# A change to a kernel

A Trainium2 kernel in Tile for eight cores. Each change is traced through the code before it is run; then its result is given, and at the end why.

## The inputs

From the reference program:

~~~python
D_MODEL = 2048
BATCH = 1
SEQ = 256
DEPTH = 1
CHUNK = 64
Q_BLOCK = 128
MIX_WIDTH = D_MODEL
DIFF_HEADS = 4
DIFF_QK_DIM = 128
DIFF_V_DIM = 2 * DIFF_QK_DIM
DIFF_WIDTH = DIFF_HEADS * DIFF_V_DIM
GMLP_CHUNK = 128
GMLP_GROUPS = 8
GMLP_GROUP_DIM = 128
GMLP_WIDTH = GMLP_GROUPS * GMLP_GROUP_DIM
IN_DIM = 3 * DIFF_HEADS * 2 * DIFF_QK_DIM // 2 * 2 // 2 * 1 + 0
IN_DIM = 2 * (DIFF_HEADS * 2 * DIFF_QK_DIM) + DIFF_WIDTH + 2 * GMLP_WIDTH
NUM_BUCKETS = 32
MAX_DISTANCE = 128
FFN_HIDDEN = ((8 * D_MODEL // 3 + 255) // 256) * 256
PLE_DIM = 256
EPS = 1e-6
NEG_INF = -1e30
N_META = 16
POOL_WIDTH = D_MODEL
POOL_WINDOWS = (2, 4, 8, 16)
N_POOL_GROUPS = len(POOL_WINDOWS)
POOL_GROUP = POOL_WIDTH // N_POOL_GROUPS
CONV_WIDTH = D_MODEL
CONV_K = 3
N_BRANCHES = 2
FFN_HIDDEN_2 = ((8 * D_MODEL // 3 + 255) // 256) * 256
IN_PROJ_WIDTH = POOL_WIDTH + 3 * CONV_WIDTH + N_BRANCHES * D_MODEL
_drawn_inputs = setup_float32
def setup_float32(seed=0):
    out = dict(first_inputs(seed))
    for name, value in second_inputs(seed + 1).items():
        if name != "x":
            out[name + "_2"] = value
    return out
def setup_float32(seed=0):
    import zlib
    import numpy as np
    out = dict(_drawn_inputs(seed))
    spreads = {}
    factors = {'lambda_k1': 2.957,
     'lambda_q2': 2.884,
     'gmlp_ln_b': 7.168,
     'norm_mix_g_2': 2.977,
     'b_gate_2': 8.0,
     'pool_scale_2': 30.933,
     'norm_ffn_g_2': 14.984,
     'norm_final_g_2': 7.719}
    for name, (base, spread) in spreads.items():
        noise = np.random.default_rng([zlib.crc32(name.encode()), seed]).standard_normal(out[name].shape)
        drawn = base * np.exp(spread * noise) if base else spread * noise
        out[name] = __import__('jax').numpy.asarray(drawn.astype(out[name].dtype))
    for name, factor in factors.items():
        out[name] = (out[name] * factor).astype(out[name].dtype)
    return out
def setup_inputs():
    return {k: jnp.asarray(v).astype(jnp.bfloat16) for k, v in setup_float32(0).items()}
~~~

## The kernel

This version passes the check below. Parts that the changes do not touch are left out, as marked.

~~~python
import heapq
import numpy as np
import concourse.bass as bass
import concourse.tile as tile
from concourse import mybir
BF = mybir.dt.bfloat16
F32 = mybir.dt.float32
I32 = mybir.dt.int32
ALU = mybir.AluOpType
ACT = mybir.ActivationFunctionType
AX = mybir.AxisListType
GROUPS = [list(range(8))]
EPS = 1e-6
SCALE = 128 ** -0.5
NEG = -1e30
D = 2048
HID = 704
SLOT = 3072
W8 = ("core_a", "core_b", "hbm")
def input_shard_spec():
    return {
        "w_out": (None, None, W8),
# ... lines 23 to 39 left out
def _bucket_onehot():
    first = [0, 1, 2, 3, 4, 5, 6, 7, 8, 12, 16, 23, 32, 46, 64, 91]
    table = np.zeros((32, 384), np.float32)
    for i in range(383):
        delta = i - 255
        n = abs(delta)
        b = max(k for k in range(16) if n >= first[k])
        table[b + (16 if delta > 0 else 0), i] = 1.0
    return table
def _core_table():
    t = np.zeros((8, 128, 8), np.float32)
    for r in range(8):
        g = r // 2
        t[r, :, 0] = 1.0 if r < 4 else 0.0
        t[r, :, 1] = 0.0 if r < 4 else 1.0
        t[r, :, 2] = 1.0 if g >= 1 else 0.0
        t[r, :, 3] = 1.0 if g >= 2 else 0.0
        t[r, :, 4] = 1.0 if g >= 3 else 0.0
        t[r, :, 5] = 1.0 / (2, 4, 8, 16)[g]
        t[r, :, 6] = 0.8 if r < 4 else 0.0
    return t
V_LAM = 0
V_SUB = 4
V_FFN = 8
V_MIX = 16
V_FFN2 = 18
V_PSC = 20
V_FG = 22
V_CW = 24
V_BGA = 30
V_BGB = 32
def kernel(tc: tile.TileContext, ins: dict, outs: list) -> None:
    nc = tc.nc
    V, S, P, T, G = nc.vector, nc.scalar, nc.gpsimd, nc.tensor, nc.sync
    out = outs[0]
    from contextlib import ExitStack
    with ExitStack() as stack:
        cp = stack.enter_context(tc.tile_pool(name="const", bufs=1))
        wp = stack.enter_context(tc.tile_pool(name="wts", bufs=18))
        evp = stack.enter_context(tc.tile_pool(name="ev", bufs=4))
        sp = stack.enter_context(tc.tile_pool(name="act", bufs=2))
        tp = stack.enter_context(tc.tile_pool(name="tmp", bufs=2))
        pm = stack.enter_context(tc.tile_pool(name="pm", bufs=6, space=bass.MemoryType.PSUM))
        ps = stack.enter_context(tc.tile_pool(name="ps", bufs=2, space=bass.MemoryType.PSUM))
        dp = stack.enter_context(tc.tile_pool(name="dram", bufs=1, space=bass.MemoryType.DRAM))
# ... lines 85 to 99 left out
        def wdma(dst, src):
            i = G.dma_start(out=dst, in_=src)
            if hold[0] is not None:
                tc.add_manual_dep(
# ... lines 104 to 110 left out
            if len(wdmas) >= w:
                tc.add_manual_dep(
# ... lines 113 to 125 left out
        def run_due():
            if clk[2]:
                return
            clk[2] = True
            while due and due[0][0] <= clk[0]:
                resume(heapq.heappop(due)[2])
            clk[2] = False
        def cmm(o, w_, x_, **kw):
            T.matmul(o, w_, x_, **kw)
            if not idle[0]:
                n = 1
                for d in x_.shape[1:]:
                    n *= d
                clk[0] += max(n / 1950.0, 0.16)
        def resume(g):
            try:
                d = next(g)
            except StopIteration:
                return
            clk[3] += 1
            heapq.heappush(due, (clk[0] + d, clk[3], g))
        dv = [0.0]
        def use(c):
            dv[0] = max(dv[0], clk[0]) + c
            return dv[0] - clk[0]
        def spawn(g):
            clk[3] += 1
            heapq.heappush(due, (clk[0], clk[3], g))
            run_due()
        def flush():
            clk[0] += clk[1]
            clk[1] = 0.0
            run_due()
# ... lines 159 to 171 left out
        def until(t):
            flush()
            idle[0] = True
            while due and due[0][0] <= t:
                clk[0] = max(clk[0], due[0][0])
                run_due()
            idle[0] = False
            clk[0] = max(clk[0], t)
        def mm(o, w_, x_, **kw):
            lastmm[0] = T.matmul(o, w_, x_, **kw)
            n = 1
            for d in x_.shape[1:]:
                n *= d
            clk[1] += n / 1950.0
            if not clk[2] and clk[1] > 0.35:
                flush()
        def slot():
            return wp.tile([128, SLOT], BF, name="w", tag="w")
# ... lines 190 to 195 left out
        ones_w = cp.tile([128, 256], BF, name="ones_w")
        V.memset(ones_w[:], 1.0)
        def warm(n):
            p_ = ps.tile([128, 256], F32, name="wup", tag="ps")
            for _ in range(n):
                T.matmul(p_[:, :], ones_w[:, 0:128], ones_w[:], start=True, stop=True)
# ... lines 202 to 205 left out
        identf = cp.tile([128, 128], F32, name="identf")
        S.dma_start(out=identf[:], in_=ident_d[:, :])
        g1r = cp.tile([16, 128], BF, name="g1r")
# ... lines 209 to 213 left out
        vecA = cp.tile([16, 128], BF, name="vecA")
        vecB = cp.tile([64, 128], BF, name="vecB")
        V.memset(vecA[:], 0.0)
        V.memset(vecB[:], 0.0)
        def pdma(after=None, **kw):
            i = P.dma_start(**kw)
            if after is not None:
                tc.add_manual_dep(
                    i.ins,
                    wdmas[after].ins.name,
                    mybir.DependencyInfo(mybir.DependencyClass.Sync, mybir.DependencyReason.DATA),
                    reason="stream order",
                )
        def vload(t, row, n, src, after=None):
            pdma(after, out=t[row : row + n, :], in_=src.rearrange("(n c) -> n c", c=128))
        rbc = cp.tile([32, 1], BF, name="rbc")
# ... lines 230 to 257 left out
        ctab = cp.tile([128, 8], F32, name="ctab")
# ... lines 259 to 277 left out
        gbs = cp.tile([1, 256], BF, name="gbs")
# ... lines 279 to 283 left out
        negr = cp.tile([1, 128], BF, name="negr")
        V.memset(negr[:], 0.0)
        V.memset(negr[:, 0:64], NEG)
        ones_b = cp.tile([128, 1], BF, name="ones_b")
        V.memset(ones_b[:], 1.0)
        ones_f = cp.tile([128, 128], F32, name="ones_f")
        V.memset(ones_f[:], 1.0)
        identb = cp.tile([128, 128], BF, name="identb")
        V.tensor_copy(identb[:], identf[:])
        def rsq(dst, v, parts=128):
            y = tp.tile([128, 2], F32, name="rsq_y")
            m = tp.tile([128, 2], F32, name="rsq_m")
            y0, y1 = y[:parts, 0:1], y[:parts, 1:2]
            m0, m1 = m[:parts, 0:1], m[:parts, 1:2]
            V.tensor_scalar(y0.bitcast(I32), v.bitcast(I32), -0.5, float(0x5F3759DF), op0=ALU.mult, op1=ALU.add)
            yield 0.2
            V.scalar_tensor_tensor(m0, v, y0, y0, op0=ALU.mult, op1=ALU.mult)
            yield 0.25
            V.scalar_tensor_tensor(y1, m0, 3.0, y0, op0=ALU.subtract, op1=ALU.mult)
            yield 0.2
            V.scalar_tensor_tensor(m1, v, y1, y1, op0=ALU.mult, op1=ALU.mult)
            yield 0.25
            V.scalar_tensor_tensor(dst, m1, 12.0, y1, op0=ALU.subtract, op1=ALU.mult)
            yield 0.2
        RD = D ** 0.5 / 16.0
        pg = ps.tile([128, 16], BF, name="pg", tag="ps")
        T.transpose(pg[:, :], g1r[:, :], identb[:16, :16])
        g1 = cp.tile([128, 16], F32, name="g1")
        V.tensor_copy(g1[:], pg[:, :])
        rxc, rxb, xdg = [None, None], [None, None], [None, None]
        def x_chain(h):
            sx = tp.tile([128, 2], F32, name="sx")
            sq = tp.tile([128, 2048], BF, name="sqx", tag="sq", bufs=1)
# ... lines 317 to 319 left out
            v = tp.tile([128, 1], F32, name="vx")
            V.scalar_tensor_tensor(v[:], sx[:, 0:1], D * EPS, sx[:, 1:2], op0=ALU.add, op1=ALU.add)
            r0 = tp.tile([128, 1], F32, name="r0")
            yield 0.2
            yield from rsq(r0[:], v[:])
            r = cp.tile([128, 1], F32, name=f"rxc{h}")
            V.tensor_scalar(r[:], r0[:], RD, None, op0=ALU.mult)
            rxc[h] = r
            dg = tp.tile([128, 128], F32, name="dg", bufs=2)
            V.tensor_scalar(dg[:], identf[:], r[:, 0:1], None, op0=ALU.mult)
            xdg[h] = dg
        def x_spread(h):
            p_ = ps.tile([128, 128], F32, name="prb", tag="ps")
            T.matmul(p_[:, :], ones_f[:], xdg[h][:], start=True, stop=True)
            rb = cp.tile([128, 128], F32, name=f"rxb{h}")
            V.tensor_copy(rb[:], p_[:, :])
            rxb[h] = rb
            done.add(("x", h))
        def x_transpose(h):
            for q in range(4):
                if q < 2:
                    pt = ps.tile([128, 4, 128], BF, name="pt", tag="ps")
                else:
                    pt = pm.tile([128, 4, 128], BF, name="ptm", tag="pm")
# ... lines 344 to 356 left out
        pq = [pm.tile([128, 4, 128], F32, name="pq", tag="pm") for h in range(2)]
        pv_ = [pm.tile([128, 256], F32, name="pvn", tag="pm") for h in range(2)]
# ... lines 359 to 378 left out
        bdram = dp.tile([128 * 384], BF, name="bdram")
        bias = cp.tile([128, 256], BF, name="bias")
        vtA = cp.tile([128, 16], F32, name="vtA")
        neglam = cp.tile([128, 1], F32, name="lam")
        sub = cp.tile([128, 2], F32, name="sub")
        wst = cp.tile([128, 2, 128], BF, name="wst")
        hT = [cp.tile([128, 2, 128], F32, name=f"hT{h}") for h in range(2)]
        lnbm = early[:, 2304:2560]
        lngm = cp.tile([128, 256], BF, name="lngm")
        gbm = cp.tile([1, 256], BF, name="gbm")
        def bias_chain():
            V.tensor_copy(rbb, rbc[:, 0:1].to_broadcast([32, 128]))
            yield 1.3
            pb = pm.tile([128, 384], F32, name="pb", tag="pm")
# ... lines 393 to 402 left out
        def vecs_chain():
            pvA = ps.tile([128, 16], BF, name="pvA", tag="ps")
            T.transpose(pvA[:, :], vecA[:, :], identb[:16, :16])
            V.tensor_copy(vtA[:], pvA[:, :])
            prod = tp.tile([128, 2], F32, name="prod", bufs=1)
# ... lines 408 to 411 left out
            pl = ps.tile([128, 2], F32, name="pl", tag="ps")
            T.matmul(pl[:, :], ones_f[:], prod[:], start=True, stop=True)
            el = tp.tile([128, 2], F32, name="el", bufs=1)
# ... lines 415 to 419 left out
        def gmlp_setup_chain():
            pt = ps.tile([128, 2, 128], BF, name="pt", tag="ps")
            for j in range(2):
                T.transpose(pt[:, j, :], wsn[:, j, :], identb[:])
            V.tensor_copy(wst[:], pt[:, :, :])
            V.memset(wst[64:128, :, 0:64], 0.0)
            V.tensor_scalar(lngm[:], lngB, ctab[:, 1:2], 1.0 / 16.0, op0=ALU.mult, op1=ALU.mult)
            V.tensor_scalar(lnbm, lnb, ctab[:, 1:2], None, op0=ALU.mult)
            V.tensor_scalar(gbm[:], gbs[:], ctab[0:1, 1:2], None, op0=ALU.mult)
            yield 0.0
        turns = [0, 0]
        def turn(h):
            turns[h] += 1
            return f"s{h}{turns[h] % 2}"
        def gather(dst, src, h, stream=None):
            with tc.collective(
                replica_groups=GROUPS, shared_outs=[dst], sems=1, stream=stream or turn(h)
            ) as cc:
                inc = cc.remote_dma_broadcast_einops(
                    dst, src, remote_sem=cc.sems[0], repeat="R p f -> S p R f"
                )
                cc.wait_inc(cc.sems[0], inc, acquire=[dst])
        def all2all(dst, src, h):
            with tc.collective(
                replica_groups=GROUPS, shared_outs=[dst], sems=1, stream=turn(h)
            ) as cc:
                inc = cc.remote_dma_broadcast_einops(
                    dst, src, remote_sem=cc.sems[0], rearrange="R p S f -> S p R f"
                )
                cc.wait_inc(cc.sems[0], inc, acquire=[dst])
        EVW = 292
        def ev_tile(w):
            t = evp.tile([128, 8, EVW], BF, name="ev", tag="ev")
            return t[:, :, :].rearrange("p a b -> p (a b)")[:, : 8 * w].rearrange("p (a b) -> p a b", a=8)
        def kview(ev, w=128):
            return ev[:, :, : 2 * w].rearrange("p r (j t) -> p r j t", j=2)
        def put_ss(src, col, hx):
            sq = tp.tile([128, 2, 128], BF, name="sqh")
            S.activation(sq[:], hx[:, :, :], ACT.Square)
            def rest(eps=D * EPS / 8):
                p_ = ps.tile([128, 1], F32, name="pss", tag="ps")
                for j in range(2):
                    T.matmul(p_[:, :], sq[:, j, :], ones_b[:], start=(j == 0), stop=(j == 1))
                return V.tensor_scalar(src[:, col : col + 1], p_[:, :], eps, None, op0=ALU.add)
            return rest
        def get_r(ev, col, r):
            ss = tp.tile([128, 1], F32, name="ssr")
            V.tensor_reduce(ss[:], ev[:, :, col : col + 1], axis=AX.XY, op=ALU.add)
            yield 0.2
            yield from rsq(r, ss[:])
        def diag(ev, col):
            r = tp.tile([128, 1], F32, name="rr")
            yield from get_r(ev, col, r[:])
            dg = tp.tile([128, 128], F32, name="dg", bufs=2)
            V.tensor_scalar(dg[:], identf[:], r[:, 0:1], RD, op0=ALU.mult, op1=ALU.mult)
            return dg
        def spread(dg):
            p_ = ps.tile([128, 128], F32, name="prb", tag="ps")
            T.matmul(p_[:, :], ones_f[:], dg[:], start=True, stop=True)
            rb = sp.tile([128, 144], F32, name="rb")
            V.tensor_copy(rb[:, 0:128], p_[:, :])
            return rb
# ... lines 482 to 497 left out
        def load_rows(name):
            src = ins[name]
            if len(src.shape) == 3:
                src = src.rearrange("o k n -> (o k) n")
            views = []
            for c in range(6):
                m = 128 if c < 5 else 64
                w = slot()
                for a in range(2):
                    wdma(w[:m, a * 1024 : (a + 1) * 1024], src[c * 128 : c * 128 + m, a * 1024 : (a + 1) * 1024])
                views.append(w[:m, :D])
            return views
        def glu_load(wv, a, b):
            wdma(wv[:, :, 0:HID], a)
            G.dma_start(out=wv[:, :, HID : HID + 64], in_=b[:, :, 640:HID])
            wdma(wv[:, :, HID + 64 : 2 * HID], b[:, :, 0:640])
        def glu_tile(w, j, s_):
            o_ = j * 128 + s_ * (HID + 64)
            return w[:, o_ : o_ + 128]
# ... lines 517 to 535 left out
                    w = slot()
                    wv = f1v[c] = w[:, : 4 * HID].rearrange("p (k n) -> p k n", k=2)
                    wdma(wv[:, :, 0:HID], w1[:, ks, :])
                    G.dma_start(out=wv[:, :, HID : HID + 64], in_=w3[:, ks, 640:HID])
                else:
                    wv = f1v[c]
                    wdma(wv[:, :, HID + 64 : 2 * HID], w3[:, ks, 0:640])
                    f1.extend(wv[:, j, :] for j in range(2))
        f1_load(range(6))
        metan = late[0:16, :D]
        metao = cp.tile([16, 256], BF, name="metao")
        pn = late[:, 2048:2560].rearrange("p (h d) -> p h d", h=2)
        gfin = cp.tile([128, 256], BF, name="gfin")
        vtB = cp.tile([128, 64], F32, name="vtB")
        hb = cp.tile([128, 4], F32, name="hb")
        hps = cp.tile([128, 2], F32, name="hps")
        metaT = cp.tile([128, 2, 16], BF, name="metaT")
        pT = cp.tile([128, 2, 256], BF, name="pT")
        cdg = cp.tile([128, 6, 128], BF, name="cdg")
        def gload(row, n, src):
            G.dma_start(out=vecB[row : row + n, :], in_=src.rearrange("(n c) -> n c", c=128))
        small += [
            lambda: gload(V_MIX, 2, ins["norm_mix_g_2"][:]),
            lambda: gload(V_FG, 2, ins["final_norm_g"][:]),
            lambda: gload(V_FFN2, 2, ins["norm_ffn_g_2"][:]),
            lambda: gload(V_PSC, 2, ins["pool_scale_2"][:]),
            lambda: gload(V_CW, 6, ins["conv_w_2"].rearrange("k d -> (k d)")),
            lambda: gload(V_BGA, 2, ins["b_gate_2"][bass.ds(o256, 256)]),
            lambda: gload(V_BGB, 2, ins["b_gate_2"][bass.ds(o256 + 2048, 256)]),
            lambda: G.dma_start(out=metan, in_=ins["meta_tokens_2"][:, :]),
            lambda: G.dma_start(out=metao[:], in_=ins["meta_tokens_2"][:, bass.ds(o256, 256)]),
            lambda: G.dma_start(out=pn, in_=ins["p"].rearrange("a b (h t) d -> t (a b h) d", h=2)),
            lambda: G.dma_start(out=gfin[:], in_=ins["norm_final_g_2"][:].partition_broadcast(128)),
        ]
        f2, plg, plu, poolw, convw, wo, wi2 = [], [], [], [], [], [], []
        def mid_load(after):
            hold[0] = after
            f1_load(range(10, 16))
            window[0] = 4
            f2[:] = load_rows("ffn_w2")
            plg[:] = load_cols("pl_w_gate", 16, 256, 8)
            plu[:] = load_cols("pl_w_up", 2, 256, 2)
            w_in2 = ins["w_in_2"].rearrange("(k p) n -> p k n", p=128)
            for c in range(8):
                if c == 1:
                    window[0] = 3
                w = slot()
                wv = w[:, :].rearrange("p (k s n) -> p k s n", k=2, s=6)
                for k in range(2):
                    wdma(
                        wv[:, k, :, :],
                        w_in2[:, 2 * c + k, :].rearrange("p (s m) -> p s m", s=6)[:, :, bass.ds(o256, 256)],
                    )
                wi2.extend([wv[:, i, :, :] for i in range(2)])
            w = slot()
            wv = w[:, :1024].rearrange("p (k n) -> p k n", k=4)
            wdma(wv, ins["pool_w_2"].rearrange("o (k p) n -> p (o k) n", p=128))
            poolw[:] = [wv[:, i, :] for i in range(4)]
            convw[:] = load_cols("conv_out_w_2", 16, 256, 8)
            wo[:] = load_cols("w_o_2", 16, 256, 8)
        wgu = ins["w_gate_up_2"].rearrange("(k p) n -> p k n", p=128)
        og = G.snap(pid * HID)
        og2 = G.snap(pid * HID + 8 * HID)
        gu, dn = [], []
        def dn_load():
            src = ins["w_down_2"].rearrange("(r q) n -> q r n", r=8)
            tails = None
            for r in range(8):
                if r % 2 == 0:
                    w = slot()
                wv = w[:, (r % 2) * 1280 : (r % 2 + 1) * 1280].rearrange("p (j n) -> p j n", j=5)
                wdma(wv, src[0:640, r, :].rearrange("(j p) n -> p j n", p=128))
                dn.append([wv[:, j, :] for j in range(5)])
            w = slot()
            wv = w[0:64, :2048].rearrange("p (r n) -> p r n", r=8)
            wdma(wv, src[640:704, :, :])
            for r in range(8):
                dn[r].append(wv[:, r, :])
        def gu_load(cs, after=None):
            hold[0] = after
            for c in cs:
                w = slot()
                wv = w[:, : 4 * HID].rearrange("p (k n) -> p k n", k=2)
                ks = slice(2 * c, 2 * c + 2)
                glu_load(wv, wgu[:, ks, bass.ds(og, HID)], wgu[:, ks, bass.ds(og2, HID)])
                gu.extend(wv[:, i, :] for i in range(2))
        def late_setup():
            pvB = ps.tile([128, 64], BF, name="pvB", tag="ps")
            T.transpose(pvB[:, :], vecB[:, :], identb[:64, :64])
            V.tensor_copy(vtB[:], pvB[:, :])
            V.tensor_scalar(hb[:], vtB[:, V_BGA : V_BGA + 4], 0.5, None, op0=ALU.mult)
            yield 0.2
            for i in range(6):
                S.activation(cdg[:, i, :], identb[:], ACT.Copy, scale=vtB[:, V_CW + i : V_CW + i + 1])
            V.tensor_scalar(hps[:], vtB[:, V_PSC : V_PSC + 2], 0.5, None, op0=ALU.mult)
            msq = tp.tile([16, D], BF, name="msq", tag="sq", bufs=1)
            mss = tp.tile([16, 1], F32, name="mss", bufs=1)
            S.activation(msq[:], metan, ACT.Square, accum_out=mss[:])
            yield 2.0
            V.tensor_scalar(mss[:], mss[:], D * EPS, None, op0=ALU.add)
            yield 0.2
            mr = tp.tile([16, 1], F32, name="mr", bufs=1)
            yield from rsq(mr[:], mss[:], parts=16)
            V.tensor_scalar(metao[:], metao[:], mr[:, 0:1], RD, op0=ALU.mult, op1=ALU.mult)
            yield 0.5
            pt = ps.tile([128, 2, 16], BF, name="pt", tag="ps")
            for j in range(2):
                T.transpose(pt[:, j, :], metao[:, j * 128 : (j + 1) * 128], identb[:16, :16])
            for j in range(2):
                V.tensor_scalar(metaT[:, j, :], pt[:, j, :], vcol(V_MIX, j), None, op0=ALU.mult)
            for k in range(2):
                pt = ps.tile([128, 2, 128], BF, name="pt", tag="ps")
                for h in range(2):
                    T.transpose(pt[:, h, :], pn[:, h, k * 128 : (k + 1) * 128], identb[:])
                V.tensor_copy(pT[:, k, :].rearrange("p (h t) -> p h t", h=2), pt[:, :, :])
        def vcol(c, j=0):
            if c < 16:
                return vtA[:, c + j : c + j + 1]
            return vtB[:, c + j : c + j + 1]
        kT, vN = [None, None], [None, None]
        mixed = [None, None]
        gms = [None, None]
        GL = 3.0
        psgs = [None, None]
        gdum = cp.tile([1, 1], F32, name="gdum")
        def psg_start(h):
            psg = pm.tile([128, 2, 128], F32, name="psg", tag="pm")
            for j in range(2):
                c = slice(j * 128, (j + 1) * 128)
                cmm(
                    psg[:, j, :], lnbm[:, c], wst[:, j, :], start=(j == 0), stop=False, skip_group_check=True
                )
                cmm(psg[:, j, :], ones_w[0:1, 0:128], gbm[:, c], start=False, stop=False, skip_group_check=True)
            psgs[h] = psg
        def gmlp_chain(h, evs, gN, uT):
            yield 1.2 if h == 0 else 2.0
            mv = tp.tile([128, 2], F32, name="mv")
            V.bn_aggr(mv[:], evs[:, 4:8, :].rearrange("p r c -> p (r c)"))
            yield 0.2
            ve = tp.tile([128, 1], F32, name="ve")
            V.tensor_scalar(ve[:], mv[:, 1:2], EPS, None, op0=ALU.add)
            rs = tp.tile([128, 1], F32, name="rs")
            yield 0.2
            g = rsq(rs[:], ve[:])
            yield next(g)
            vn = sp.tile([128, 256], BF, name="vn")
            V.scalar_tensor_tensor(vn[:], gN[:], mv[:, 0:1], lngm[:], op0=ALU.subtract, op1=ALU.mult)
            yield from g
            while h == 1 and "outA" not in done:
                yield 0.05
            wsr = sp.tile([128, 2, 128], BF, name="wsr")
            S.activation(wsr[:], wst[:], ACT.Copy, scale=rs[:, 0:1])
            yield 1.1 if h == 0 else 0.7
            while h == 1 and "pssA" not in done:
                yield 0.05
            psg = psgs[h]
            for j in range(2):
                c = slice(j * 128, (j + 1) * 128)
                cmm(psg[:, j, :], vn[:, c], wsr[:, j, :], start=False, stop=True, skip_group_check=True)
            yield 0.3
            while ("dgo", h) not in done:
                yield 0.05
            gm = sp.tile([128, 2, 128], F32, name="gm", tag="g3")
            V.tensor_tensor(gm[:], psg[:, :, :], uT[:], op=ALU.mult)
            gms[h] = gm
            done.add(("gm", h))
        def stat_chain(h, gN, uT):
            yield 0.2
            while h == 1 and "msrc0" not in done:
                yield 0.05
            st = sp.tile([128, 6], F32, name="st")
            V.bn_stats(st[:], gN[:])
            evs = sp.tile([128, 8, 6], F32, name="evs")
            gather(evs[:], st[:], h)
            yield 0.4
            spawn(gmlp_chain(h, evs, gN, uT))
        def mix_chain(h):
            n = 128 * (h + 1)
            rb2 = rxb[h][:].unsqueeze(1).to_broadcast([128, 2, 128])
            rc_ = rxc[h][:, 0:1]
            qT = sp.tile([128, 2, 128], BF, name="qT")
            kT[h] = cp.tile([128, 2, 128], BF, name=f"kT{h}")
            vN[h] = cp.tile([128, 256], BF, name=f"vN{h}")
            uT = sp.tile([128, 2, 128], F32, name="uT", tag="g1")
            while h == 1 and ("dgo", 0) not in done:
                yield 0.05
            gN = sp.tile([128, 256], F32, name="gN", tag="g2")
            if h == 1:
                S.activation(gN[:], pv_[h][:, :], ACT.Gelu_apprx_tanh, scale=rc_)
            while h == 1 and "msrc0" not in done:
                yield 0.05
            V.scalar_tensor_tensor(kT[h][:], pq[h][:, 2:4, :], 1.0, rb2, op0=ALU.mult, op1=ALU.mult)
            V.scalar_tensor_tensor(qT[:], pq[h][:, 0:2, :], SCALE, rb2, op0=ALU.mult, op1=ALU.mult)
            if h == 0:
                S.activation(gN[:], pv_[h][:, :], ACT.Gelu_apprx_tanh, scale=rc_)
            spawn(stat_chain(h, gN, uT))
            plg_ = pm.tile([128, 2, n], F32, name="plog", tag="pm")
            for m in range(2):
                cmm(
                    plg_[:, m, :], identb[:], bias[:, 256 - n : 256], start=(m == 0), stop=False, skip_group_check=True
                )
                cmm(
                    plg_[:, m, n - 64 : n], negr[:], ones_w[0:1, 0:64], start=False, stop=False, skip_group_check=True
                )
            yield 0.3 if h == 0 else 0.8
            if h == 1:
                S.activation(uT[:], kT[h][:], ACT.Gelu_apprx_tanh)
            for m in (1, 0):
                for b in range(h + 1):
                    cmm(
                        plg_[:, m, b * 128 : (b + 1) * 128],
                        qT[:, m, :],
                        kT[b][:, m, :],
                        start=False,
                        stop=(b == h),
                        skip_group_check=True,
                    )
            nb = tp.tile([128, 2], F32, name="nb")
            yield 0.4
            while h == 1 and "msrc0" not in done:
                yield 0.05
            V.tensor_reduce(nb[:], plg_[:, :, :], axis=AX.X, op=ALU.max, negate=True)
            pr = sp.tile([128, 2, 256], BF, name="pr", tag="pg")
            sm = tp.tile([128, 2], F32, name="sm")
# ... lines 760 to 770 left out
            pat = ps.tile([128, 2, 2, 128], BF, name="pat", tag="ps")
# ... lines 772 to 774 left out
            atT = sp.tile([128, 2, 2, 128], BF, name="atT")
            V.tensor_copy(atT[:, :, : h + 1, :], pat[:, :, : h + 1, :])
            rc = tp.tile([128, 2], F32, name="rc")
# ... lines 778 to 782 left out
            po = pm.tile([128, 2, 256], F32, name="po", tag="pm")
# ... lines 784 to 789 left out
            o1 = tp.tile([128, 256], F32, name="o1", tag="os")
            S.activation(o1[:], po[:, 1, :], ACT.Copy, scale=rc[:, 1:2])
            yield 0.7 + 0.2 * h
            o = sp.tile([128, 256], BF, name="o")
# ... lines 794 to 796 left out
            osq = tp.tile([128, 256], BF, name="osq")
            oss = tp.tile([128, 1], F32, name="oss")
# ... lines 799 to 802 left out
            ov = tp.tile([128, 1], F32, name="ov")
            V.tensor_scalar(ov[:], oss[:], 256 * EPS, None, op0=ALU.add)
            orr = tp.tile([128, 1], F32, name="orr")
            yield 0.2
            yield from rsq(orr[:], ov[:])
            dgo = sp.tile([128, 128], BF, name="dgo")
# ... lines 809 to 813 left out
            pon = pm.tile([128, 2, 128], F32, name="pon", tag="pm")
# ... lines 815 to 819 left out
            src = sp.tile([128, 2, 128], BF, name="msrc", tag="src", bufs=4)
# ... lines 821 to 831 left out
            mixed[h] = kview(ev)
            yield GL - 0.6 if h == 0 else GL + 0.7
            done.add(("mixed", h))
        def proj(dstps, w, mv, ncol=2):
            for c in range(ncol):
                for k in range(16):
                    mm(
                        dstps[:, c, :],
                        w[k][:, c * 128 : (c + 1) * 128],
                        mv[:, k // 2, k % 2, :],
                        start=(k == 0),
                        stop=(k == 15),
                    )
        evh = [None, None]
        rbs = [None, None]
        def norm_chain(h, p_, gain, key, first=False):
# ... lines 848 to 850 left out
            src = sp.tile([128, EVW], BF, name="hsrc", tag="hs")
# ... lines 852 to 868 left out
            evh[h] = ev
            if key == "gu" and h == 1:
                done.add("hB")
            yield GL - 0.6 if first and h == 0 else GL
            done.add((key, h))
            dg = yield from diag(ev, 256)
# ... lines 875 to 877 left out
        def out_half(h):
            p_ = pm.tile([128, 2, 128], F32, name="pout", tag="pm")
# ... lines 880 to 890 left out
                        mixed[h][:, k // 2, k % 2, :],
                        start=False,
                        stop=(k == 15),
                        skip_group_check=True,
                    )
            flush()
            spawn(norm_chain(h, p_, V_FFN, "f1", True))
            if h == 0:
                done.add("outA")
        hid = [None, None]
        hidg = [[None, None], [None, None]]
        def evac_chain(h, key, p_, j0):
            while (key + "r", h) not in done:
                yield 0.1
            rbv = rbs[h][:, 0:128].unsqueeze(1)
            m = 2 if j0 < 4 else 1
            n = 4 if j0 < 4 else 3
            ab = tp.tile([128, 4, 128], BF, name="ab", bufs=3)
            V.tensor_tensor(ab[:, :n, :], p_[:, :n, :], rbv.to_broadcast([128, n, 128]), op=ALU.mult)
            use(0.6 if j0 < 4 else 0.55)
            abv = ab[:, : 2 * m, :].rearrange("p (i s) t -> p i s t", s=2)
            sl = tp.tile([128, 2, 128], BF, name="sl", bufs=3)
            S.activation(sl[:, :m, :], abv[:, :, 0, :], ACT.Silu)
            if j0 == 4:
                up = tp.tile([64, 128], BF, name="upx")
                V.tensor_copy(up[:], ab[64:128, 2, :])
                s6 = tp.tile([64, 128], BF, name="s6")
                S.activation(s6[:], ab[0:64, 2, :], ACT.Silu)
            yield 1.0
            use(0.25)
            V.tensor_tensor(hid[h][:, j0 : j0 + m, :], sl[:, :m, :], abv[:, :, 1, :], op=ALU.mult)
            if j0 == 4:
                V.tensor_tensor(hid[h][0:64, 5, :], s6[:], up[:], op=ALU.mult)
            if key == "gu" and j0 > 0:
                i = j0 // 4
                while h == 0 and i == 1 and "hB" not in done:
                    yield 0.05
                hg_ = slot()[:, :].rearrange("p (r f) -> p r f", r=8)
                gather(hg_, hid[h][:, 3 * i : 3 * i + 3, :].rearrange("p j t -> p (j t)"), h)
                hidg[h][i] = hg_
                yield GL + 1.2
                done.add(("hg", i, h))
                return
            yield 0.3
            done.add((key, "hid", j0, h))
        def ffn1(h, w, key, outer=()):
            wait((key, h))
            mv = kview(evh[h])
            hid[h] = sp.tile([128, 6, 128], BF, name="hid")
            if key == "gu":
                V.memset(hid[h][64:128, 5, :], 0.0)
            if outer:
                banks = [pm.tile([128, 4, 128], F32, name="pf1", tag="pm") for _ in range(3)]
                for k in range(16):
                    if k in outer:
                        yield
                    for j in range(5):
                        for s in range(2):
                            mm(
                                banks[j // 2][:, 2 * (j % 2) + s, :],
                                glu_tile(w[k], j, s),
                                mv[:, k // 2, k % 2, :],
                                start=(k == 0 and j % 2 == 0 and s == 0),
                                stop=(k == 15),
                                skip_group_check=True,
                            )
                    mm(
                        banks[2][:, 2, :],
                        w[k][:, 640:768],
                        mv[:, k // 2, k % 2, :],
                        start=False,
                        stop=(k == 15),
                        skip_group_check=True,
                    )
                flush()
                for i, j0 in enumerate((0, 2, 4)):
                    spawn(evac_chain(h, key, banks[i], j0))
                yield
                return
            for j0 in (0, 2, 4):
                js = [j for j in (j0, j0 + 1) if j < 5]
                p_ = pm.tile([128, 4, 128], F32, name="pf1", tag="pm")
                for i, j in enumerate(js):
                    for s in range(2):
                        for k in range(16):
                            mm(
                                p_[:, 2 * i + s, :],
                                glu_tile(w[k], j, s),
                                mv[:, k // 2, k % 2, :],
                                start=(k == 0),
                                stop=(k == 15),
                            )
                if j0 == 4:
                    for k in range(16):
                        mm(
                            p_[:, 2, :],
                            w[k][:, 640:768],
                            mv[:, k // 2, k % 2, :],
                            start=(k == 0),
                            stop=(k == 15),
                        )
                flush()
                spawn(evac_chain(h, key, p_, j0))
                yield
        def sum_chain(h, ev):
            yield GL + 0.8
            p_ = pm.tile([128, 256], F32, name="psum8", tag="pm")
            for r in range(8):
                cmm(p_[:, :], identb[:], ev[:, r, :], start=(r == 0), stop=(r == 7))
            yield 0.3
            hv = hT[h][:].rearrange("p j t -> p (j t)")
            src = sp.tile([128, 2, 128], BF, name="h2src", tag="src", bufs=4)
            V.tensor_tensor(src[:].rearrange("p j t -> p (j t)"), hv, p_[:, :], op=ALU.add)
            ev = ev_tile(256)
            gather(ev, src[:].rearrange("p j t -> p (j t)"), h)
            V.tensor_tensor(hv, hv, p_[:, :], op=ALU.add)
            evh[h] = ev
            use(0.7)
            yield 0.6 + GL
            done.add(("h2", h))
        def ffn2(h, w):
            for j0 in (0, 2, 4):
                wait(("f1", "hid", j0, h))
            src = sp.tile([128, 8, 256], BF, name="rsrc", tag="rs")
            sv = src[:].rearrange("p s (j t) -> p (s j) t", j=2)
            for q in range(4):
                p_ = pm.tile([128, 4, 128], F32, name="pf2", tag="pm")
                order = [(c, k) for c in range(4) for k in range(5)]
                tail = [(c, 5) for c in range(4)]
                order = tail + order if q % 2 else order + tail
                for n, (c, k) in enumerate(order):
                    m = 128 if k < 5 else 64
                    mm(
                        p_[:, c, :],
                        w[k][:, (4 * q + c) * 128 : (4 * q + c + 1) * 128],
                        hid[h][:m, k, :],
                        start=(n == 0),
                        stop=(n == 23),
                        skip_group_check=True,
                    )
                if q % 2 == 0:
                    V.tensor_copy(sv[:, 4 * q : 4 * q + 4, :], p_[:, :, :])
                else:
                    S.activation(sv[:, 4 * q : 4 * q + 4, :], p_[:, :, :], ACT.Copy)
                flush()
                if q < 3:
                    yield
            ev = ev_tile(256)
            all2all(ev, src[:], h)
            spawn(sum_chain(h, ev))
            yield
        upT = cp.tile([128, 2, 256], F32, name="upT")
        def ple_up():
            p_ = pm.tile([128, 2, 256], F32, name="pup", tag="pm")
            for c in range(2):
                for k in range(2):
                    mm(
                        p_[:, c, :], plu[k][:, c * 128 : (c + 1) * 128], pT[:, k, :], start=(k == 0), stop=(k == 1)
                    )
            S.activation(upT[:], p_[:, :, :], ACT.Copy, scale=0.5)
        def ple_chain(h, p_):
            th = tp.tile([128, 2, 128], F32, name="th", tag="e", bufs=6)
            S.activation(th[:], p_[:, :, :], ACT.Tanh, scale=0.5)
            yield 0.5
            uv = upT[:, :, h * 128 : (h + 1) * 128]
            use(1.6)
            V.scalar_tensor_tensor(th[:], th[:], 1.0, uv, op0=ALU.add, op1=ALU.mult)
            V.tensor_tensor(hT[h][:], hT[h][:], th[:], op=ALU.add)
            width = 144 if h == 0 else 128
            pre = width - 128
            src = sp.tile([128, EVW], BF, name="hsrc", tag="hs")
            rest1 = put_ss(src, 2 * width, hT[h])
            hg = tp.tile([128, 2, 128], F32, name="hg", tag="e", bufs=6)
            for j in range(2):
                V.tensor_scalar(hg[:, j, :], hT[h][:, j, :], vcol(V_FG, j), None, op0=ALU.mult)
            rest2 = put_ss(src, 2 * width + 1, hg)
            for j in range(2):
                V.tensor_scalar(
                    src[:, j * width + pre : (j + 1) * width], hg[:, j, :], vcol(V_MIX, j), None, op0=ALU.mult
                )
                if pre:
                    V.tensor_copy(src[:, j * width : j * width + pre], metaT[:, j, :])
            yield 2.2
            while h == 1 and ("psrc", 0) not in done:
                yield 0.05
            rest1()
            rest2(0.0)
            ev = ev_tile(2 * width + 2)
            gather(ev, src[:, : 2 * width + 2], h)
            evh[h] = ev
            hgs[h] = hg
            yield GL
            done.add(("w2", h))
            pre = 16 if h == 0 else 0
            wd = 128 + pre
            r1 = tp.tile([128, 1], F32, name="r1c")
            r2 = tp.tile([128, 1], F32, name="r2c")
            v2 = tp.tile([128, 1], F32, name="v2c")
            ssg = tp.tile([128, 1], F32, name="ssg")
            yield from get_r(ev, 2 * wd, r1[:])
            dg = tp.tile([128, 2, 128], F32, name="dg2", bufs=1)
            V.tensor_reduce(ssg[:], ev[:, :, 2 * wd + 1 : 2 * wd + 2], axis=AX.XY, op=ALU.add)
            V.scalar_tensor_tensor(v2[:], ssg[:], r1[:, 0:1], r1[:], op0=ALU.mult, op1=ALU.mult)
            V.tensor_scalar(v2[:], v2[:], RD * RD, D * EPS, op0=ALU.mult, op1=ALU.add)
            yield 0.2
            yield from rsq(r2[:], v2[:])
            V.scalar_tensor_tensor(r2[:], r2[:], RD * RD, r1[:], op0=ALU.mult, op1=ALU.mult)
            V.tensor_scalar(dg[:, 0, :], identf[:], r1[:, 0:1], RD, op0=ALU.mult, op1=ALU.mult)
            V.tensor_scalar(dg[:, 1, :], identf[:], r2[:, 0:1], None, op0=ALU.mult)
            yield 2.8 if h == 0 else 1.5
            prb = ps.tile([128, 2, 128], F32, name="prb", tag="ps")
            T.matmul(prb[:, :, :], ones_f[:], dg[:], start=True, stop=True)
            rb = sp.tile([128, 144], F32, name="rb")
# ... lines 1104 to 1110 left out
        def ple(h):
            wait(("h2", h))
            p_ = pm.tile([128, 2, 128], F32, name="pple", tag="pm")
            proj(p_, plg, kview(evh[h]))
            flush()
            spawn(ple_chain(h, p_))
        ubuf = cp.tile([128, 2, 272], F32, name="ubuf")
        cvbuf = cp.tile([128, 2, 272], BF, name="cvbuf")
# ... lines 1119 to 1123 left out
        def pool_chain(h, p_):
# ... lines 1125 to 1135 left out
            for i in range(4):
                o0 = t0 - (16 - 2 * st) if st < 8 else t0
                n = t0 + 128 - o0
                b = tp.tile([128, 2, 144], F32, name=f"pool{i % 2}", bufs=1)
# ... lines 1140 to 1151 left out
            psrc = sp.tile([128, 2, 128], BF, name="psrc", tag="src", bufs=4)
# ... lines 1153 to 1158 left out
            use(0.4)
            yield 0.4 + GL + (1.4 if h else 0.0)
            plm[h] = tp.tile([128, 2, 2, 128], BF, name="plmine")
            V.tensor_copy(plm[h][:].rearrange("p r j t -> p r (j t)"), evp[:, bass.ds(pair, 2), :])
            yield 0.4
            done.add(("pl", h))
        def conv_chain(h, p_):
# ... lines 1166 to 1173 left out
            vv = tp.tile([128, 2, 144], F32, name="vv", tag="e", bufs=6)
# ... lines 1175 to 1178 left out
            pcv = ps.tile([128, 2, 128], F32, name="pcv", tag="ps")
# ... lines 1180 to 1186 left out
            cv = tp.tile([128, 2, 128], F32, name="cv", tag="e", bufs=6)
# ... lines 1188 to 1191 left out
        def gc_chain(h, p_):
            while ("w2r", h) not in done:
                yield 0.1
            wd = 144 if h == 0 else 128
            gcs[h] = tp.tile([128, 2, 144], F32, name="gc", tag="e", bufs=6)
            rf = rbs[h][:, 0:wd].unsqueeze(1).to_broadcast([128, 2, wd])
            V.tensor_tensor(gcs[h][:, :, :wd], p_[:, :, :], rf, op=ALU.mult)
            use(0.37)
            done.add(("gc", h))
        def gb_chain(h, p_):
            while ("cv", h) not in done:
                yield 0.1
            csrc = sp.tile([128, 2, 128], BF, name="csrc", tag="src", bufs=4)
            V.tensor_tensor(csrc[:], p_[:, :, :], cvs[h][:], op=ALU.mult)
            evc_[h] = ev_tile(256)
            gather(evc_[h], csrc[:].rearrange("p j t -> p (j t)"), h)
            yield 0.6 + GL
            done.add(("cvg", h))
        def gate_chain(h, p_, i):
# ... lines 1211 to 1213 left out
            gx = tp.tile([128, 2, 128], F32, name="gx", tag="e", bufs=6)
# ... lines 1215 to 1230 left out
        def win2(h):
# ... lines 1232 to 1234 left out
            gates[h] = sp.tile([128, 2, 2, 128], F32, name="gt", tag="pg")
            def seg(s, full):
                n = wd if full else 128
                p_ = pm.tile([128, 2, n], F32, name="pw2", tag="pm")
# ... lines 1239 to 1249 left out
            if h == 0:
                p2 = [pm.tile([128, 2, wd], F32, name="pw2", tag="pm") for _ in range(2)]
# ... lines 1252 to 1280 left out
            p_ = pm.tile([128, 2, 2, 128], F32, name="pw2", tag="pm")
# ... lines 1282 to 1299 left out
        def ya_chain(h, pa):
            while ("gate", 0, h) not in done:
                yield 0.1
            ya = tp.tile([128, 2, 128], F32, name="ya", tag="e", bufs=6)
            V.tensor_tensor(ya[:], pa[:, :, :], gates[h][:, 0, :, :], op=ALU.mult)
            use(0.335)
            yas[h] = ya
            done.add(("ya", h))
        def yb_chain(h, pb_):
            while ("ya", h) not in done or ("gate", 1, h) not in done:
                yield 0.1
            yb = tp.tile([128, 2, 128], F32, name="yb", tag="e", bufs=6)
            V.tensor_tensor(yb[:], pb_[:, :, :], gates[h][:, 1, :, :], op=ALU.mult)
            src = sp.tile([128, 2, 128], BF, name="ysrc", tag="src", bufs=4)
            V.tensor_tensor(src[:], yas[h][:], yb[:], op=ALU.add)
            ev = ev_tile(256)
            gather(ev, src[:].rearrange("p j t -> p (j t)"), h)
            evh[h] = ev
            yield 0.9 + GL
            done.add(("y", h))
        def branch_a(h):
            wait(("pl", h))
            pa = pm.tile([128, 2, 128], F32, name="pya", tag="pm")
            for c in range(2):
                for k in range(4):
                    mm(
                        pa[:, c, :], poolw[k][:, c * 128 : (c + 1) * 128], plm[h][:, k // 2, k % 2, :],
                        start=(k == 0), stop=(k == 3),
                    )
            flush()
            spawn(ya_chain(h, pa))
        def branch_b(h):
            wait(("cvg", h))
            pb_ = pm.tile([128, 2, 128], F32, name="pyb", tag="pm")
            proj(pb_, convw, kview(evc_[h]))
            flush()
            spawn(yb_chain(h, pb_))
        def wo_half(h):
            wait(("y", h))
            p_ = pm.tile([128, 2, 128], F32, name="pwo", tag="pm")
            proj(p_, wo, kview(evh[h]))
            flush()
            spawn(norm_chain(h, p_, V_FFN2, "gu"))
        gf32 = []
        ssall = cp.tile([128, 2, 17], F32, name="ssall")
        def final_setup():
            g_ = sp.tile([128, 256], F32, name="gf32", tag="g1")
            S.activation(g_[:], gfin[:], ACT.Copy, scale=RD)
            gf32.append(g_)
            V.memset(ssall[:, :, 16:17], D * EPS)
        def down(h):
            pp = [pm.tile([128, 128], F32, name="pdn", tag="pm") for _ in range(2)]
            for c in range(2):
                mm(pp[c][:, :], hT[h][:, c, :], identf[:], start=True, stop=False)
            src = sp.tile([128, EVW], BF, name="fsrc", tag="hs")
            ss = tp.tile([128, 2], F32, name="ssf", bufs=1)
            def part(i, c):
                order = [(r, j) for r in range(8) for j in range(3 - i)]
                tail = [(r, 2) for r in range(8)] if i else []
                order = tail + order if c else order + tail
                for n, (r, j) in enumerate(order):
                    m = 64 if i == 1 and j == 2 else 128
                    mm(
                        pp[c][:, :],
                        hidg[h][i][:m, r, j * 128 : (j + 1) * 128],
                        dn[r][3 * i + j][:m, c * 128 : (c + 1) * 128],
                        start=False,
                        stop=(i == 1 and n == 23),
                    )
                flush()
            wait(("hg", 0, h))
            part(0, 0)
            part(0, 1)
            yield
            wait(("hg", 1, h))
            for c in range(2):
                part(1, c)
                spawn(stat_chain2(h, c, pp[c], src, ss))
            spawn(final_chain(h, src, ss))
            yield
        def stat_chain2(h, c, p_, src, ss):
            yield 0.2
            sq = tp.tile([128, 128], BF, name="sqf")
            S.activation(sq[:], p_[:, :], ACT.Square, accum_out=ss[:, c : c + 1])
            V.tensor_tensor(
                src[:, c * 128 : (c + 1) * 128], p_[:, :], gf32[0][:, c * 128 : (c + 1) * 128], op=ALU.mult
            )
            done.add(("st", c, h))
        def final_chain(h, src, ss):
            while ("st", 1, h) not in done:
                yield 0.1
            gather(ssall[:, h, 0:16].rearrange("p (r c) -> p r c", r=8), ss[:], h, f"e{h}")
            ev2 = ev_tile(256)
            gather(ev2, src[:, :256], h)
            yield 1.3
            st = tp.tile([128, 1], F32, name="ssr")
            V.tensor_reduce(st[:], ssall[:, h, :], axis=AX.X, op=ALU.add)
            yield 0.2
            r = tp.tile([128, 1], F32, name="rfin")
            yield from rsq(r[:], st[:])
            yield 0.3
            fo = sp.tile([128, 8, 256], BF, name="fo", tag="rs")
            o2 = out.rearrange("o t d -> (o t) d")
            for a, b, e in ((0, 2, V), (2, 4, S), (4, 7, V), (7, 8, S)):
                if e is V:
                    V.tensor_scalar(fo[:, a:b, :], ev2[:, a:b, :], r[:, 0:1], None, op0=ALU.mult)
                else:
                    S.activation(fo[:, a:b, :], ev2[:, a:b, :], ACT.Copy, scale=r[:, 0:1])
            for a, b in ((0, 2), (2, 4), (4, 8)):
                G.dma_start(
                    out=o2[h * 128 : (h + 1) * 128, a * 256 : b * 256],
                    in_=fo[:, a:b, :].rearrange("p r c -> p (r c)"),
                )
            done.add(("out", h))
        x_transpose(0)
        spawn(x_chain(0))
        spawn(bias_chain())
        s1(0, 0)
        x_transpose(1)
        spawn(x_chain(1))
        s1(1, 0)
        s1(0, 1)
        until(11.0)
        spawn(vecs_chain())
        s1(0, 2)
        s1(1, 1)
        until(14.4)
        s1(0, 3, [0])
        spawn(gmlp_setup_chain())
        x_spread(0)
        s1(0, 3, [1])
        x_spread(1)
        s1(0, 3, [2, 3])
        until(17.75)
        wait(("x", 0))
        spawn(mix_chain(0))
        s1(1, 2, range(2))
        psg_start(0)
        s1(1, 2, range(2, 4))
        s1(1, 3)
        wait(("x", 1))
        print("S1B", clk[0])
        spawn(mix_chain(1))
        psg_start(1)
        fill[0] = 5.0
        out_half(0)
        fa = ffn1(0, f1, "f1", outer=(7,))
        next(fa)
        fill[0] = 0.0
        out_half(1)
        next(fa)
        fb = ffn1(1, f1, "f1", outer=(5,))
        next(fb)
        spawn(late_setup())
        for _ in ffn2(0, f2):
            pass
        ple_up()
        next(fb)
        ple(0)
        for _ in ffn2(1, f2):
            pass
        wa = win2(0)
        for _ in range(3):
            next(wa)
        ple(1)
        for _ in wa:
            pass
        branch_a(0)
        branch_b(0)
        wb = win2(1)
        next(wb)
        gu_load(range(8), lastmm[0])
        dn_load()
        next(wb)
        next(wb)
        wo_half(0)
        for _ in wb:
            pass
        ga = ffn1(0, gu, "gu", outer=(3, 9))
        next(ga)
        branch_a(1)
        branch_b(1)
        next(ga)
        wo_half(1)
        next(ga)
        final_setup()
        gb = ffn1(1, gu, "gu")
        next(gb)
        next(gb)
        next(gb)
        da = down(0)
        next(da)
        next(da)
        db = down(1)
        next(db)
        next(db)
        wait(("out", 0))
        wait(("out", 1))
~~~

## The check

Each version is built for the chip and then run in the instruction-level simulator with its race detector on. The run must end, and the outputs must be finite and agree with the reference within bounds. A version can fail by a data race, a semaphore race, a deadlock, NaN or inf, wrong values, a read of memory that it has not written, or a refusal by the build. The simulator fills memory that was never written with NaN and refuses most reads of bytes that still belong to an earlier tile. Tile gives a tile its slot at its first write; tiles of one tag take their slots in the order in which the code first writes them, while other ready work may be reordered; a deadlock over slots is found when the kernel is built.

## Change 1, to the kernel above

~~~diff
--- before.py
+++ after.py
@@ -638,16 +638,19 @@
             yield from rsq(mr[:], mss[:], parts=16)
             V.tensor_scalar(metao[:], metao[:], mr[:, 0:1], RD, op0=ALU.mult, op1=ALU.mult)
             yield 0.5
+            yield 0.5
             pt = ps.tile([128, 2, 16], BF, name="pt", tag="ps")
             for j in range(2):
                 T.transpose(pt[:, j, :], metao[:, j * 128 : (j + 1) * 128], identb[:16, :16])
             for j in range(2):
                 V.tensor_scalar(metaT[:, j, :], pt[:, j, :], vcol(V_MIX, j), None, op0=ALU.mult)
+            yield 0.4
             for k in range(2):
                 pt = ps.tile([128, 2, 128], BF, name="pt", tag="ps")
                 for h in range(2):
                     T.transpose(pt[:, h, :], pn[:, h, k * 128 : (k + 1) * 128], identb[:])
                 V.tensor_copy(pT[:, k, :].rearrange("p (h t) -> p h t", h=2), pt[:, :, :])
+                yield 0.7
         def vcol(c, j=0):
             if c < 16:
                 return vtA[:, c + j : c + j + 1]
@@ -993,7 +996,7 @@
                 spawn(evac_chain(h, key, p_, j0))
                 yield
         def sum_chain(h, ev):
-            yield GL + 0.8
+            yield GL + 0.8 + 0.6 * h
             p_ = pm.tile([128, 256], F32, name="psum8", tag="pm")
             for r in range(8):
                 cmm(p_[:, :], identb[:], ev[:, r, :], start=(r == 0), stop=(r == 7))
~~~

### Trace

1. The hunks, in order.
   - `late_setup`, first added line: a second `yield 0.5` before `pt` `[128, 2, 16]` (tag "ps", 2 bufs, PSUM).
   - `late_setup`, second: `yield 0.4` between the `metaT` writes and the `pT` loop.
   - `late_setup`, third: `yield 0.7` after each `V.tensor_copy(pT[:, k, :]...)`, inside `for k in range(2)`.
   - `sum_chain`: the first yield becomes `GL + 0.8 + 0.6 * h`, so 3.8 for h=0 and 4.4 for h=1. It precedes `psum8` (tag "pm", 6 bufs).
   No shape, index, tile or semaphore changes. Only the trace-time order of emitted instructions moves.

2. What a yield does. `resume` calls `next(g)` and pushes `(clk[0] + d, clk[3], g)`; `run_due` pops entries whose time is at most `clk[0]`. Code after a new yield is therefore traced later, among other instructions. Tile derives dependencies from traced order, so a read traced before its write gets no edge from it.

3. Who reads `pT`? `ple_up` does: `mm(p_[:, c, :], plu[k]..., pT[:, k, :], ...)`. It is called straight after the `ffn2(0, f2)` loop, with no `wait` on any key for `pT`. The question is whether `late_setup` has traced both copies by then.

4. Delay of `late_setup` from its spawn. Old: 0.2 + 2.0 + 0.2 + rsq (0.2+0.25+0.2+0.25+0.2 = 1.1) + 0.5 = 4.0, then everything through `pT`. New: 4.5 to `metaT`, 4.9 to `pT` k=0, 5.6 to `pT` k=1. The last 0.7 follows the final write and only delays StopIteration.

5. Clock advance between `spawn(late_setup())` and `ple_up()`. `ffn2(0)` issues 4 q × 24 matmuls with moving `hid[h][:m, k, :]`, n = 128. Each adds 128/1950 = 0.0656, so 96 add 6.30. The flush after each q carries `clk[1]` into `clk[0]`, and `mm` flushes above 0.35. By the end of q=3 at least 6.3 has passed, beyond 5.6.

6. Does resumption lag by granularity? Each step is rescheduled from the current `clk[0]`, so lag accumulates. `mm` flushes once `clk[1] > 0.35`, every 6 matmuls (0.394). There are about 8 timed steps before `metaT`: 0.2, 2.0, 0.2, five in rsq, then 0.5, 0.5, 0.4, 0.7. With ticks of 0.394: 0.2→1 tick; 2.0→6 (2.36); 0.2→1; five rsq yields→1 each, 5; 0.5→2; 0.5→2; 0.4→2; 0.7→2. Sum = 21 ticks, while 96 matmuls give 16 ticks. That contradicts the comfortable margin of step 5.

7. Correction: what else moves the clock? Before the first q, `ffn2` runs `wait(("f1", "hid", j0, h))`; the body of `wait` is left out, but it must let due chains run until the key is done. `evac_chain(0)` was spawned at the end of `next(fa)`'s second call, before `next(fb)`, whose first call runs k=0..4 with 11 matmuls each = 55 × 0.0656 = 3.6. Those keys need about 1.3, so the waits are probably already met and add nothing. The `cmm` calls in other chains can advance `clk[0]` too, yet few are live here.

8. Recount on the old text: 1+6+1+5+2 = 15 ticks, then `metaT` and `pT` both traced, at 15 of 16. The old code just fits, in line with it passing. The new text needs 17 for `metaT`, 19 for `pT` k=0, 21 for k=1. After `ffn2`'s flush at tick 16 neither `pT` half is written.

9. Does anything add ticks before the `ple_up` read? `next(fb)` follows `ple_up()`, so it does not. In `ple_up`, `mm` with n=256 adds 0.131 each; three reach 0.394 and flush once, after c=0,k=0, c=0,k=1 and c=1,k=0 were traced. Both k halves are read before that. Spawn time could carry residual `clk[1]`, worth at most one tick.

10. Flush boundaries: 24 matmuls are exactly 4 groups of six, so q boundaries add no extra ticks; the `flush()` there finds zero. Sixteen stands.

11. Consequence. `pT = cp.tile([128, 2, 256], BF, name="pT")` has bufs=1 and no earlier writer. A matmul traced before the `pT` copies reads bytes never written. The simulator holds NaN there and refuses or propagates it; an unwritten tile may also be caught when built, since it has no slot before its first write.

12. The `metaT` read sits in `ple_chain(0)`, after `ple(0)` and the whole of `next(fb)`, 11 × 11 = 121 matmuls, so it is written in time.

13. `sum_chain`: h=1 delays by 0.6; its reader `ple(1)` has `wait(("h2", h))`, and the key is set after `evh[h] = ev`. The `ev` gather ordering follows tile dependencies. This closes.

14. Forecast: the earliest fault is `ple_up` reading `pT` before `late_setup` has traced its writes, a read of unwritten memory. The left-out body of `wait` is the one thing that could add clock time.

Verdict before the run: it reads memory that it has not written, or goes out of bounds (chance of passing: 24 in 100).

### Result

The version read memory that it had not written, or went out of bounds.

~~~text
concourse.bass_interp.WorkerFailure: Worker process crashed during simulation: 1 (exit code 1), 2 (exit code 1), 3 (exit code 1), 4 (exit code 1), 5 (exit code 1), 6 (exit code 1), 7 (exit code 1), 8 (exit code 1)
Worker 1 raised RuntimeError: Attempt to read data for sbuf tensor pT_250 (id: 49) accessed memory that's uninitialized
(The other workers' errors are in this exception's `raised`, and on stderr.)
~~~

## Trying a fix

Step 11 found it: `pT_250` (id 49) is the tile `pT`, which `ple_up` reads before the delayed copies of `late_setup` are traced. The repair must order that read after both copies: a key set in `late_setup` and awaited in `ple_up` does this and keeps every new yield.

~~~diff
--- before.py
+++ after.py
@@ -651,4 +651,5 @@
                     T.transpose(pt[:, h, :], pn[:, h, k * 128 : (k + 1) * 128], identb[:])
                 V.tensor_copy(pT[:, k, :].rearrange("p (h t) -> p h t", h=2), pt[:, :, :])
+                done.add(("pT", k))
                 yield 0.7
         def vcol(c, j=0):
@@ -1045,4 +1046,5 @@
         upT = cp.tile([128, 2, 256], F32, name="upT")
         def ple_up():
+            wait(("pT", 1))
             p_ = pm.tile([128, 2, 256], F32, name="pup", tag="pm")
             for c in range(2):
~~~

The key `("pT", 1)` is added only after the second copy is traced, and `metaT` is written before it, so later readers of both see written bytes. The chain is already queued, so the wait likely ends. The wait moves the trace clock by about two units, which may shift `sum_chain(0)` among the "pm" tiles. No tile stays open across a new yield in `late_setup`, so a deadlock over slots looks unlikely. Chance of passing: 87 in 100.

The patched version passed the check.

The run confirms that both `pT` copies are now traced before `ple_up` reads them and that `wait(("pT", 1))` ends; the forecast only guessed this, since the body of `wait` is left out. The patch cures the fault and keeps every new yield. It no longer lets the two `pT` copies fall among the matmuls of the second `next(fb)`. The try's "about two units" rests on the same left-out body: by the flush count, the delays still outstanding after `ffn2(0, f2)` come to about 1.2 units. Its "No tile stays open" is too wide: `metao` is written before the first new yield and read after it, but it comes from the `bufs=1` pool under a name of its own, so no later tile waits for its slot. `mix_chain` reads `bias` with no printed key, a place to check. The patched version was not run on a chip.

## Why change 1 failed

Program order is fixed while tracing: a chain's code after a `yield` is emitted once the modelled clock has passed its delay, and a read traced before its write gets no dependency on it. Before the change no key protected `ple_up` either; the 15 flushes that the setup needed merely fitted in the 16 of `ffn2(0, f2)`.

A chip would be harmed too (not run): the matmuls would use whatever SBUF held, and `upT` feeds `hT` through `ple_chain`.

The trace in hindsight. Step 8, with the flush count of step 6, decided it: neither `pT` half is traced after `ffn2`.

Step 6 is false in "about 8 timed steps before `metaT`": there are ten (0.2, 2.0, 0.2, five in `rsq`, 0.5, 0.5). Its sum of 21 is right.

Step 10's "the `flush()` there finds zero" rests on the unseen `wait`. The preceding `next(fb)` issues 55 = 9 × 6 + 1 matmuls, so one may remain. Then there are 17 flushes, which reach `metaT` but still not `pT`.

Steps 7 and 14 left open whether `wait` adds time; the first result shows that it did not add enough. Step 11's guess at a catch during the build is settled: the simulator refused the read. In the patched version, whose wait may itself move the trace clock, the check found no further fault, the longer first yield of `sum_chain` included.

To carry over. When yields are added to a chain scheduled by a modelled clock, find each reader of its tiles that has no `wait` for a key set after the writes, and count the delays at the real flush granularity against the clock advance before that reader is traced.
